# A change to a kernel

A Trainium2 kernel in raw Bass. Each change is traced through the code before it is run; then its result is given, and at the end why.

## The inputs

From the reference program:

~~~python
D_MODEL = 1024
BATCH = 1
SEQ = 128
DEPTH = 2
DEC_BATCH = 1
DEC_SEQ = 512
PAST_LEN = 128
GRID_W = 64
HEAD_DIM = 64
N_HEADS = 8
N_KV_HEADS = 2
ATTN_WIDTH = N_HEADS * HEAD_DIM
KV_WIDTH = N_KV_HEADS * HEAD_DIM
POOL_WIDTH = D_MODEL - ATTN_WIDTH
POOL_WINDOWS = (2, 4, 8, 16)
N_POOL_GROUPS = 4
POOL_GROUP_DIM = POOL_WIDTH // N_POOL_GROUPS
IN_WIDTH = ATTN_WIDTH + 2 * KV_WIDTH + POOL_WIDTH
D_FF = 2816
CONV_WIDTH = 3
Q_BLOCK = 128
ROPE_THETA = 10000.0
EPS = 1e-6
N_MOD = 6
kernel_name = 'hybrid_attn_pool_diffusion_trunk'
_drawn_inputs = setup_inputs
def setup_inputs(seed: int = 0) -> dict:
    key = jax.random.key(seed)
    ks = jax.random.split(key, 24)
    nrm = jax.random.normal
    f32 = jnp.float32
    d = D_MODEL
    return {
        'x_prompt': nrm(ks[0], (BATCH, SEQ, d), f32),
        'x_sample': nrm(ks[1], (DEC_BATCH, DEC_SEQ, d), f32),
        'cache_k': nrm(ks[2], (DEC_BATCH, DEPTH, PAST_LEN, N_KV_HEADS, HEAD_DIM), f32),
        'cache_v': nrm(ks[3], (DEC_BATCH, DEPTH, PAST_LEN, N_KV_HEADS, HEAD_DIM), f32),
        'c': nrm(ks[4], (DEC_BATCH, d), f32),
        'c_ctx': nrm(ks[5], (d,), f32),
        'w_mod': nrm(ks[6], (DEPTH, d, N_MOD * d), f32) * (0.5 * d ** -0.5),
        'b_mod': nrm(ks[7], (DEPTH, N_MOD * d), f32) * 0.01,
        'norm1_g': 1.0 + 0.05 * nrm(ks[8], (DEPTH, d), f32),
        'w_in': nrm(ks[9], (DEPTH, d, IN_WIDTH), f32) * d ** -0.5,
        'q_norm_g': 1.0 + 0.05 * nrm(ks[10], (DEPTH, HEAD_DIM), f32),
        'k_norm_g': 1.0 + 0.05 * nrm(ks[11], (DEPTH, HEAD_DIM), f32),
        'w_pool': nrm(ks[12], (DEPTH, N_POOL_GROUPS, POOL_GROUP_DIM, POOL_GROUP_DIM), f32) * POOL_GROUP_DIM ** -0.5,
        'pool_scale': 1.0 + 0.05 * nrm(ks[13], (DEPTH, POOL_WIDTH), f32),
        'w_out': nrm(ks[14], (DEPTH, d, d), f32) * d ** -0.5,
        'norm2_g': 1.0 + 0.05 * nrm(ks[15], (DEPTH, d), f32),
        'w_up': nrm(ks[16], (DEPTH, d, 2 * D_FF), f32) * d ** -0.5,
        'conv_w': nrm(ks[17], (DEPTH, CONV_WIDTH, 2 * D_FF), f32) * CONV_WIDTH ** -0.5,
        'conv_b': nrm(ks[18], (DEPTH, 2 * D_FF), f32) * 0.01,
        'w_down': nrm(ks[19], (DEPTH, D_FF, d), f32) * D_FF ** -0.5,
        'final_norm_g': 1.0 + 0.05 * nrm(ks[20], (d,), f32),
    }
def setup_inputs(seed=0):
    import zlib
    import numpy as np
    out = dict(_drawn_inputs(seed))
    spreads = {}
    factors = {'cache_k': 8.0,
     'cache_v': 6.665,
     'b_mod': 3.696,
     'q_norm_g': 8.0,
     'pool_scale': 3.926,
     'conv_b': 8.0}
    for name, (base, spread) in spreads.items():
        noise = np.random.default_rng([zlib.crc32(name.encode()), seed]).standard_normal(out[name].shape)
        drawn = base * np.exp(spread * noise) if base else spread * noise
        out[name] = __import__('jax').numpy.asarray(drawn.astype(out[name].dtype))
    for name, factor in factors.items():
        out[name] = (out[name] * factor).astype(out[name].dtype)
    return out
~~~

## The kernel

This version passes the check below. Parts that the changes do not touch are left out, as marked.

~~~python
from contextlib import ExitStack
import numpy as np
import concourse.bass as bass
from concourse import mybir
F32 = mybir.dt.float32
F32R = mybir.dt.float32r
ALU = mybir.AluOpType
ACT = mybir.ActivationFunctionType
AX_X = mybir.AxisListType.X
P = 128
HALF = P // 2
QUAD = 32
# ... lines 13 to 15 left out
WINDOWS = (2, 4, 8, 16)
PAD = max(WINDOWS) // 2
def ds(start, size):
    return bass.ds(start, size)
def shape_constants(n_prompt, n_sample, head_dim):
    ident = np.eye(P, dtype=np.float32)
    block = np.kron(np.eye(P // head_dim), np.ones((head_dim, head_dim))).astype(np.float32)
    ones = np.ones((P, P), np.float32)
    quarter = head_dim // 4
    inv = (np.float32(ROPE_THETA) ** (-np.arange(quarter, dtype=np.float32) / np.float32(quarter))).astype(np.float32)
    t = np.arange(n_sample)
    where = np.stack([t // GRID_W, t % GRID_W]).astype(np.float32)
    d = np.arange(P) % head_dim
    axis, second, freq = d // (2 * quarter), (d // quarter) % 2, d % quarter
    angle = (where[axis] * inv[freq][:, None]).astype(np.float32)
    sign = np.where(second == 1, 1.0, -1.0)[:, None]
    edges = np.ones((len(WINDOWS), 2, 2, PAD), np.float32)
    for g, w in enumerate(WINDOWS):
        for s, n in enumerate((n_prompt, n_sample)):
# ... lines 35 to 43 stand in the diff
    DEPTH, D, IN_WIDTH = w_in.shape
    TP, TS = x_prompt.shape[1], x_sample.shape[1]
    T = TP + TS
    HALF_T = T // 2
# ... lines 48 to 50 left out
    NPOOL = w_pool.shape[1]
    AW = D - NPOOL * P
# ... lines 53 to 55 left out
    NK = D // P
    NT = T // P
# ... lines 58 to 61 left out
    N_MOD = 6
    SCALE = float(HD) ** -0.5
    assert TP == P and TS % P == 0 and KV == P and PAST == P and NF % NG == 0 and HALF_T % 2 == 0
# ... lines 65 to 68 left out
    IN_U, IN_K, IN_V, IN_Q = 0, NPOOL, NPOOL + 1, NPOOL + 2
    IN_COLUMN = [AW + 2 * KV + P * g for g in range(NPOOL)] + [AW, AW + KV] + [P * t for t in range(NQ)]
# ... lines 71 to 80 left out
    THIRD = [t + 2 for L in range(DEPTH) for t in (tile_in(L), tile_up(L, 0))]
# ... lines 82 to 84 left out
    with ExitStack() as ctx:
        def sb(name, shape, dt=F32, at=ctx):
            return at.enter_context(nc.sbuf_tensor(name, shape, dt))
        def sem(name):
            return ctx.enter_context(nc.semaphore(name))
        x = sb("x", [P, NK, T])
        w_raw = sb("w_raw", [P, 2, FG, P])
        w_hi = sb("w_hi", [P, 2, FG, P], F32R)
# ... lines 93 to 103 stand in the diff
        cond = sb("cond", [P, 2, NK])
        eps = sb("eps", [P, 2])
        wp = sb("wp", [P, NPOOL, P])
        past = sb("past", [P, 2, P])
# ... lines 108 to 111 left out
        v_feat = sb("v_feat", [P, T])
        prob = [sq[:, 0, :], sq[:, 1, :], v_feat[:, :]]
        small = sb("small", [P, 3, 4])
        rtok = sb("rtok", [P, NT])
# ... lines 116 to 121 stand in the diff
            with ExitStack() as own:
                xin = sb("xin", [P, NT, D], at=own)
                rows = sb("rows", [P, DEPTH, 3, P], at=own)
                cond_rows = sb("cond_rows", [2 * NK, P], at=own)
                N_FIRST = 6
                w_first = sb("w_first", [P, N_FIRST, 2 * D], at=own)
# ... lines 128 to 130 left out
            with ExitStack() as own:
# ... lines 132 to 137 left out
                rope = sb("rope", [P, 2, TS], at=own)
# ... lines 139 to 141 left out
                U_W = U_S + TS + PAD
                u = sb("u", [P, NPOOL, U_W], at=own)
# ... lines 144 to 151 left out
        with ExitStack() as own:
            yout = sb("yout", [P, NT, D], at=own)
            yf = sb("yf", [P, 2, T], at=own)
        pair = [ctx.enter_context(nc.psum_tensor(f"pair{i}", [P, 2 * 512], F32)) for i in range(4)]
        LIN0 = 512 - HALF_T
        lin = [pair[i][:, LIN0:LIN0 + T] for i in range(4)]
        MODP = 832
        V_BMOD, V_CONVB, V_N1, V_N2, V_PS, V_QG, V_KG = (0, 0), (0, 48), (0, 92), (0, 100), (0, 108), (0, 112), (0, 113)
# ... lines 160 to 163 left out
        def v(L, place, i, n=1):
            return vec[:, L, place[0], ds(place[1] + i, n)]
        s_const, s_rows, s_x = sem("const_loaded"), sem("rows_loaded"), [sem(f"x_loaded{b}") for b in range(5)]
        s_crow = sem("cond_rows_loaded")
        s_vec_t, s_vec = sem("vec_transposed"), sem("vec_ready")
        s_cond, s_eps = sem("cond_ready"), sem("eps_ready")
        s_xt, s_xe, s_xe_dve = sem("x_transposed"), sem("x_evacuated"), sem("x_evacuated_by_vector")
        s_c32, s_c32z = sem("cond_columns_ready"), sem("cond_columns_cleared")
        s_frow, s_ft = sem("first_rows_copied"), sem("first_transposed")
        s_xhat = sem("x_scaled")
        s_raw = [sem(f"w_loaded{i}") for i in range(2)]
        s_whi, s_wlo = sem("w_hi_ready"), sem("w_lo_ready")
        s_lin, s_free = sem("lin_done"), sem("lin_free")
        s_gain, s_mfirst = sem("gain_ready"), sem("first_used")
# ... lines 178 to 183 stand in the diff
        s_qsq, s_qst, s_qsd, s_qrs = sem("qk_squared"), sem("qk_stat"), sem("qk_std"), sem("qk_rstd_ready")
        s_nrq, s_kn, s_shuf = sem("rq_negated"), sem("key_normed"), sem("qk_shuffled")
        s_rp, s_qk = sem("rope_part"), sem("qk_ready")
        s_vf, s_vt, s_val, s_pkt, s_pk = sem("v_copied"), sem("v_transposed"), sem("values_ready"), sem("past_transposed"), sem("past_key_ready")
        s_kt, s_kout = sem("new_key_transposed"), sem("new_key_copied")
        s_past, s_wp = sem("past_loaded"), sem("w_pool_loaded")
        s_out = sem("outputs_written")
        s_upad, s_u, s_tree, s_tstep, s_pooled = sem("pads_cleared"), sem("u_ready"), sem("window_sums"), sem("tree_step"), sem("pooled")
        s_pm, s_phi, s_plo = sem("pool_mixed"), sem("pool_hi"), sem("pool_lo")
        s_qs_hi, s_qs, s_ks_hi, s_ks = sem("query_hi"), sem("query_split"), sem("key_hi"), sem("keys_split")
        s_first, s_const0 = [sem(f"first_loaded{i}") for i in range(8)], sem("ident_loaded")
        s_s, s_max, s_neg, s_exp, s_rec, s_prob = sem("scores_done"), sem("max_ready"), sem("neg_max_ready"), sem("exp_done"), sem("reciprocal_ready"), sem("prob_ready")
        s_pt, s_pte, s_o, s_ohi, s_olo = sem("prob_transposed"), sem("prob_t_ready"), sem("head_done"), sem("o_hi"), sem("o_lo")
        s_ctr, s_tap, s_silu = sem("conv_centre"), sem("conv_tap"), sem("silu_ready")
        s_act, s_ahi, s_alo = sem("act_ready"), sem("act_hi_ready"), sem("act_lo_ready")
        s_y, s_yt, s_ye, s_yn = sem("y_gained"), sem("y_transposed"), sem("y_copied"), sem("y_normed")
        block = ctx.enter_context(nc.Block())
        w_in_v = [w_in[L].rearrange("(k p) n -> p k n", p=P) for L in range(DEPTH)]
        w_out_v = [w_out[L].rearrange("(k p) n -> p k n", p=P) for L in range(DEPTH)]
        w_up_v = [w_up[L].rearrange("(k p) n -> p k n", p=P) for L in range(DEPTH)]
        w_down_v = [w_down[L].rearrange("(k p) n -> p k n", p=P) for L in range(DEPTH)]
        def unit(C, k):
            return (C - 2) * NK + k
        def mlp_chunks(L, g):
            first = L * N_MOD + 5 + 3 * g
            return [C if C < DEPTH * N_MOD else None for C in range(first, first + 3)]
        def o_bank(pos):
            return pair[3][:, (pos % 2) * 512:(pos % 2) * 512 + NQ * P].rearrange("p (t c) -> p t c", t=NQ)
# ... lines 212 to 217 left out
        def e_of(n):
            return E_TILE.index(n) if n in E_TILE else None
# ... lines 220 to 224 left out
        def _(sp):
# ... lines 226 to 229 left out
            def load_mod(C, k, s):
                if C is None:
                    return
                if not isinstance(k, int) or unit(C, k) >= 2:
                    sp.wait_ge(s_macc, 2 * k + (2 * unit(C, 0) - 2))
                L, ch = C // N_MOD, C % N_MOD
                sp.dma_start(mod_raw[:, s, :], w_mod[L, ds(k * P, P), ch * D:(ch + 1) * D]).then_inc(s_mraw[s], 16)
            def load_first(k):
                if k >= N_FIRST:
                    sp.wait_ge(s_mfirst, k - N_FIRST + 1)
                sp.dma_start(w_first[:, k % N_FIRST, :], w_mod[0, k * P:(k + 1) * P, 0:2 * D]).then_inc(s_first[k], 16)
# ... lines 241 to 246 left out
            sp.dma_start(ident, consts[:, 0:P]).then_inc(s_const0, 16)
# ... lines 248 to 256 left out
            sp.dma_start(cst[:, P:n_const], consts[:, P:n_const]).then_inc(s_const, 16)
# ... lines 258 to 260 left out
            for L in range(DEPTH):
# ... lines 262 to 298 left out
                for g in range(NG):
                    A, B, C = mlp_chunks(L, g)
# ... lines 301 to 335 left out
            sp.wait_ge(s_out, 16 * (NT + 2 * DEPTH))
        @block.gpsimd
        def _(pool):
# ... lines 339 to 344 left out
            def add_squares(i, m):
# ... lines 346 to 350 left out
                pool.tensor_tensor(ssum[:, :], ssum[:, :], sq_slot(m), ALU.add).then_inc(s_ss, 1)
# ... lines 352 to 354 left out
            for L in range(DEPTH):
                if L > 0:
                    pool.wait_ge(s_lin, tile_in(L))
                else:
                    pool.wait_ge(s_mfirst, NK)
                    pool.wait_ge(s_sd, 1)
                    pool.wait_ge(s_xt, NK)
                    pool.wait_ge(s_vec, DEPTH)
# ... lines 363 to 368 left out
                for g in range(NPOOL):
                    pool.wait_ge(s_u, 2 * (L * NPOOL + g + 1))
                    src, lo, hi = u[:, g, :], 0, U_W
                    for r in range(g + 1):
# ... lines 373 to 375 left out
                        if r == 0 and L * NPOOL + g > 0:
                            pool.wait_ge(s_pooled, L * NPOOL + g)
                        if r > 0:
                            pool.wait_ge(s_tstep, done)
                        pool.tensor_tensor(dst[:, lo:hi], src[:, lo - left:hi - left], src[:, lo + right:hi + right],
                                           ALU.add).then_inc(s_tstep, 1)
# ... lines 382 to 388 left out
                for e in range(NE):
# ... lines 390 to 397 left out
                    pool.tensor_tensor(tgt, tgt, rope[:, 1, :], ALU.add).then_inc(s_qk, 1)
# ... lines 399 to 418 left out
        def _(act_e):
            def hi(n, s, nk):
# ... lines 421 to 423 left out
                act_e.activation(w_hi[:, s, 0:nk, :], w_raw[:, s, 0:nk, :], ACT.Copy).then_inc(s_whi, 1)
            def slot_loads(n, s):
                return n // 2 + 1 if isinstance(n, int) else (n - s) // 2 + 1
            def hi_third(n, nk, w):
                act_e.wait_ge(s_raw[0], 16 * slot_loads(n, 0))
                act_e.activation(w[:, 0:nk, :], w_raw[:, 0, 0:nk, :], ACT.Copy).then_inc(s_whi, 1)
            def hi_at(base, i, s, nk):
                act_e.wait_ge(s_raw[s], 16 * (i + (base // 2 + 1)))
                act_e.wait_ge(s_lin, 2 * i + (base + s - 1))
                act_e.activation(w_hi[:, s, 0:nk, :], w_raw[:, s, 0:nk, :], ACT.Copy).then_inc(s_whi, 1)
# ... lines 434 to 440 left out
            def std(i):
                act_e.wait_ge(s_stat, i)
                act_e.activation(rtok[:, :], pair[3][:, 0:NT], ACT.Sqrt, bias=eps[:, 0:1], scale=1.0 / D).then_inc(s_sd, 1)
            def norm(i, L, which):
                std(i)
                act_e.wait_ge(s_mod, L * N_MOD + 3 * which + 1)
                for k in range(NK):
                    for ci, a, b in SEG:
                        act_e.wait_ge(s_nt, 2 * (i * NK + k) + 1 + ci)
                        act_e.activation(in_hi[:, k, a:b], norm_t[:, k % 2, a:b], ACT.Identity,
                                         bias=mod[:, L, 3 * which, ci, k:k + 1]).then_inc(s_hhi, 1)
            for src, at, n, t in ((b_mod, 0, 48, 0), (conv_b, 48, 44, 0), (norm1_g, 92, NK, 0), (norm2_g, 100, NK, 0),
                                  (pool_scale, 108, NPOOL, 0)):
# ... lines 454 to 456 left out
            act_e.activation(cond_cols[:, :, 0:2], pair[2][0:P, 0:2 * NK].rearrange("p (c k) -> p k c", c=2),
                             ACT.Silu).then_inc(s_c32, 1)
            act_e.activation(cond[:, :, :].rearrange("p a b -> p (a b)"), pair[2][0:P, 0:2 * NK], ACT.Silu).then_inc(s_cond, 1)
# ... lines 460 to 466 left out
            for L in range(DEPTH):
                act_e.dma_start(rows[44:44 + NK, L, 2, :], final_norm_g.rearrange("(r c) -> r c", c=P)).then_inc(s_rows, 16)
            for b in range(NT):
                act_e.wait_ge(s_x[b], 16)
                if b >= 2:
# ... lines 472 to 483 stand in the diff
                    ins = act_e.activation(vec[:, L, t, 0:N_ROWS[t]], pair[2][:, t * P:t * P + N_ROWS[t]], ACT.Copy)
                ins.then_inc(s_vec, 1)
            hi(0, 0, NK)
            act_e.wait_ge(s_mfirst, NK)
            act_e.activation(first_rows, pair[0][:, 0:512], ACT.Copy).then_inc(s_frow, 1)
            hi(1, 1, NK)
            act_e.wait_ge(s_gain, 1)
            act_e.wait_ge(s_mod, 2)
            for k in range(NK):
                act_e.wait_ge(s_xhat, k + 1)
                for ci, a, b in SEG:
                    act_e.activation(in_hi[:, k, a:b], xhat[:, k, a:b], ACT.Identity,
                                     scale=gain[:, 0, 0, ci, k:k + 1],
                                     bias=mod[:, 0, 0, ci, k:k + 1]).then_inc(s_hhi, 1)
            for L in range(DEPTH):
# ... lines 499 to 501 left out
                def k_std():
                    act_e.wait_ge(s_qst, L * NE + 1)
                    act_e.activation(k_rstd[:, :], lin[3], ACT.Sqrt, bias=eps[:, 0:1], scale=1.0 / HD).then_inc(s_qsd, 1)
                def q_std():
                    act_e.wait_ge(s_qst, (L + 1) * NE)
                    act_e.activation(rq[:, 0, :], pair[3][:, 0:NQ * NT * 2], ACT.Sqrt, bias=eps[:, 1:2],
                                     scale=1.0 / (HD * SCALE ** 2)).then_inc(s_qsd, 1)
                def q_hi(e):
                    act_e.wait_ge(s_qk, L * NE + e + 1)
                    for i in range(2):
                        a = i * HALF
                        act_e.activation(q_st[a:a + HALF, 2 * (e - 1) + i, :], qk[a:a + HALF, e % 3, :],
                                         ACT.Copy).then_inc(s_qs_hi, 1)
                for n in range(N_IN):
# ... lines 516 to 518 left out
                    if e is not None:
# ... lines 520 to 529 left out
                        if e == 0:
                            act_e.activation(qk[:, 0, :], lin[n % 2], ACT.Copy).then_inc(s_free, 1)
                        else:
                            act_e.activation(qk[:, e % 3, :], lin[n % 2], ACT.Copy, scale=v(L, V_QG, 0)).then_inc(s_free, 1)
                    elif n == IN_V:
                        act_e.activation(v_feat[:, :], lin[n % 2], ACT.Copy).then_inc(s_free, 1)
# ... lines 536 to 539 left out
                    if n == IN_Q + 1:
# ... lines 541 to 544 left out
                        act_e.activation(val[:, :, :], pair[2][:, 0:T].rearrange("p (t c) -> p t c", t=NT),
                                         ACT.Copy).then_inc(s_val, 1)
                        act_e.activation(keys[:, TP:TP + PAST], pair[2][:, T:T + P], ACT.Copy).then_inc(s_pk, 1)
                        act_e.wait_ge(s_val, L + 1)
# ... lines 549 to 551 left out
                        for g in range(KV // HD):
                            for a in (g * HALF, (1 - g) * HALF):
                                act_e.activation(k_hi[a:a + HALF, g, :], keys[g * HALF:(g + 1) * HALF, :],
                                                 ACT.Copy).then_inc(s_ks_hi, 1)
                    if n == IN_Q + 2:
                        act_e.wait_ge(s_kt, L + 1)
                        act_e.activation(k_out[:, :], pair[2][:, T:T + P], ACT.Copy).then_inc(s_kout, 1)
# ... lines 559 to 563 left out
                for g in range(NPOOL):
                    act_e.wait_ge(s_pm, L * NPOOL + g + 1)
# ... lines 566 to 570 left out
                for i in range(NU + 4):
                    if i < NU:
# ... lines 573 to 579 left out
                        act_e.activation(prob[i % 3][:, 0:nkeys], lin[i % 2][:, 0:nkeys], ACT.Exp,
                                         bias=small[:, i % 3, 0:1], scale=rq_of(0, i),
                                         accum_out=small[:, i % 3, 1:2]).then_inc(s_exp, 1)
                    if 2 <= i < NU + 2:
# ... lines 584 to 588 left out
                        act_e.activation(prob_place[j % 4][:, 0:nkeys], pair[2][:, 0:nkeys], ACT.Copy).then_inc(s_pte, 1)
                    if i >= 4 and (i - 3) % NH == 0:
# ... lines 591 to 593 left out
                        act_e.activation(in_hi[:, 0:NQ, b * P:(b + 1) * P], o_bank(pos), ACT.Copy).then_inc(s_ohi, 1)
# ... lines 595 to 603 left out
                for g in range(NG):
                    def up_iter(j, nxt, nk, L=L, g=g):
                        n = (L * NG + g) * FG + j
                        base = tile_up(L, g)
                        for s in range(2):
# ... lines 609 to 614 left out
                            act_e.activation(conv[:, s, :], up_result(g, j, s), ACT.Identity, bias=v(L, V_CONVB, s * NF + g * FG + j),
# ... lines 616 to 632 left out
                    last = g == NG - 1 and L == DEPTH - 1
                    down = tile_down(L, g)
                    for m in range(NK):
                        N = down + m
                        act_e.wait_ge(s_lin, N + 1)
                        if N + 2 < DEPTH * PER_LAYER:
                            hi(N + 2, m % 2, FG if m + 2 < NK else NK)
                        if g == NG - 1:
                            squares(2 * L + 2, upd_down(L, g) + m + 1, m)
                            if L == DEPTH - 1:
                                if m >= 2:
                                    act_e.wait_ge(s_yt, m - 1)
                                act_e.activation(yf[:, m % 2, :], x[:, m, :], ACT.Copy,
                                                 scale=v(0, V_FIN, m)).then_inc(s_y, 1)
            std(2 * DEPTH)
        @block.vector
        def _(dve):
            def y_copy(m):
                dve.wait_ge(s_yt, m + 1)
                dve.tensor_copy(yout[:, :, m * P:(m + 1) * P],
                                pair[2 + m % 2][:, 0:T].rearrange("p (t c) -> p t c", t=NT)).then_inc(s_ye, 1)
# ... lines 654 to 668 left out
            def mod_unit(C, k, s, conds=(0, 1)):
                if C is None:
                    return
                half = k // 2 if isinstance(k, int) else (k - s) // 2
                mod_unit_at(C, k, s, half, isinstance(k, int) and k == 0, conds)
            def mod_unit_at(C, k, s, half, first, conds=(0, 1)):
                if C is None:
# ... lines 676 to 682 stand in the diff
                                          ALU.mult).then_inc(s_macc, 1)
                    else:
                        dve.wait_ge(s_macc, 2 * k + (2 * unit(C, 0) + ci - 1))
# ... lines 686 to 707 stand in the diff
                    for ci in range(2):
                        ins = dve.scalar_tensor_tensor(out=gain[:, L, ch // 3, ci, :], in0=mod[:, L, ch, ci, :],
                                                       scalar=1.0, in1=v(L, (V_N1, V_N2)[ch // 3], 0, NK),
                                                       op0=ALU.add, op1=ALU.mult)
                    ins.then_inc(s_gain, 1)
            def norm(i, L, which):
                dve.wait_ge(s_sd, i + 1)
                dve.reciprocal(rtok[:, :], rtok[:, :]).then_inc(s_rstd, 1)
                dve.wait_ge(s_bc, i + 1)
                dve.wait_ge(s_gain, 2 * L + which + 1)
                for k in range(NK + 1):
                    if k < NK:
                        for ci, a, b in SEG:
                            if k >= 2:
                                dve.wait_ge(s_h, 2 * (i * NK + k - 2) + 1 + ci)
                            dve.scalar_tensor_tensor(out=norm_t[:, k % 2, a:b], in0=x[:, k, a:b],
                                                     scalar=gain[:, L, which, ci, k:k + 1], in1=lin[3][:, a:b],
                                                     op0=ALU.mult, op1=ALU.mult).then_inc(s_nt, 1)
                    if k > 0:
                        for ci, a, b in SEG:
                            dve.wait_ge(s_hhi, 2 * (i * NK + k - 1) + 1 + ci)
                            dve.scalar_tensor_tensor(out=in_lo[:, k - 1, a:b], in0=norm_t[:, (k - 1) % 2, a:b],
                                                     scalar=mod[:, L, 3 * which, ci, k - 1:k],
                                                     in1=in_hi[:, k - 1, a:b].bitcast(F32),
                                                     op0=ALU.add, op1=ALU.subtract).then_inc(s_h, 1)
            def residual(N, s, L, ch, m):
                dve.wait_ge(s_lin, N + 1)
                for ci, a, b in SEG:
                    ins = dve.scalar_tensor_tensor(out=x[:, m, a:b], in0=lin[s][:, a:b],
# ... lines 737 to 754 stand in the diff
            for C in range(2):
                mod_finish(C)
            lo(1, 1, NK)
            dve.wait_ge(s_gain, 1)
            dve.wait_ge(s_mod, 2)
            for k in range(NK):
# ... lines 761 to 763 left out
                for ci, a, b in SEG:
                    dve.tensor_scalar(sq[:, k % 2, a:b], xhat[:, k, a:b], gain[:, 0, 0, ci, k:k + 1],
                                      mod[:, 0, 0, ci, k:k + 1], ALU.mult, ALU.add).then_inc(s_nt, 1)
                for ci, a, b in SEG:
                    dve.wait_ge(s_hhi, 2 * k + 1 + ci)
                    dve.wait_ge(s_nt, 2 * k + 1 + ci)
                    dve.tensor_tensor(in_lo[:, k, a:b], sq[:, k % 2, a:b], in_hi[:, k, a:b].bitcast(F32),
                                      ALU.subtract).then_inc(s_h, 1)
            for L in range(DEPTH):
                if L > 0:
                    norm(2 * L, L, 0)
                def k_norm():
                    dve.wait_ge(s_qsd, 2 * L + 1)
                    dve.reciprocal(k_rstd[:, :], k_rstd[:, :]).then_inc(s_qrs, 1)
                    dve.wait_ge(s_qrs, 2 * L + 1)
                    dve.wait_ge(s_free, L * (N_IN - NPOOL) + 1)
# ... lines 780 to 784 left out
                def q_recip():
                    dve.wait_ge(s_qsd, 2 * L + 2)
                    dve.reciprocal(rq[:, 0, :], rq[:, 0, :]).then_inc(s_qrs, 1)
                    dve.wait_ge(s_qrs, 2 * L + 2)
                    dve.tensor_scalar(rq[:, 1, :], rq[:, 0, :], -1.0, None, ALU.mult).then_inc(s_nrq, 1)
                def shuffle(e):
                    E = L * NE + e
                    if e > 0:
                        dve.wait_ge(s_free, L * (N_IN - NPOOL) + E_TILE[e] - IN_K + 1)
# ... lines 794 to 804 left out
                def window_end(g):
                    dve.wait_ge(s_tree, 4 * (L * NPOOL + g + 1))
                    for at, n in ((U_P, TP), (U_S, TS)):
# ... lines 808 to 811 left out
                def pool_low(g):
                    dve.wait_ge(s_phi, L * NPOOL + g + 1)
# ... lines 814 to 817 left out
                for n in range(N_IN):
                    N = tile_in(L) + n
                    dve.wait_ge(s_lin, N + 1)
                    if n < NPOOL:
# ... lines 822 to 825 left out
                        dve.tensor_copy(u[:, n, U_S:U_S + TS], src[:, TP:T]).then_inc(s_u, 1)
                    lo(N + 2, n % 2, NK)
                    if e_of(n - 1) is not None:
# ... lines 829 to 831 left out
                    if 2 <= n < 2 + NPOOL:
                        window_end(n - 2)
                    if n == IN_Q + 1:
                        for g in range(KV // HD):
                            for i, a in enumerate((g * HALF, (1 - g) * HALF)):
                                dve.wait_ge(s_ks_hi, (L * 2 + g) * 2 + 1)
                                own = slice(g * HALF, (g + 1) * HALF)
                                dve.tensor_tensor(k_lo[a:a + HALF, g, :], keys[own, :], k_hi[own, g, :].bitcast(F32),
                                                  ALU.subtract).then_inc(s_ks, 1)
                    if n in (IN_Q + 2, IN_Q + 3):
# ... lines 842 to 847 stand in the diff
                        shuffle(NQ)
                    if g == 1:
                        q_recip()
                q_low(3)
                if L == 0:
                    mod_finish(2)
                for i in range(NU + 1):
                    if i < NU:
# ... lines 856 to 858 left out
                        dve.tensor_reduce(small[:, i % 3, 3:4], lin[i % 2][:, 0:nkeys], AX_X, ALU.max).then_inc(s_max, 1)
# ... lines 860 to 866 left out
                    if i > 0:
# ... lines 868 to 870 left out
                        dve.reciprocal(small[:, j, 2:3], small[:, j, 1:2]).then_inc(s_rec, 1)
# ... lines 872 to 874 left out
                    if i == 2:
                        q_low(NQ)
                    if 5 <= i and (i - 4) % NH == 0:
                        o_low(L, (i - 4) // NH - 1)
# ... lines 879 to 884 stand in the diff
                    if m == 0:
                        dve.wait_ge(s_mod, L * N_MOD + 3)
                    residual(N, m % 2, L, 2, m)
                    lo(N + 2, m % 2, NK)
                    if L == 0 and m == 1:
                        mod_finish(3)
# ... lines 891 to 896 stand in the diff
                for g in range(NG):
                    base = tile_up(L, g)
                    A, B, C = mlp_chunks(L, g)
                    def up_iter(j, nxt, nk, chunk=None, j0=0, L=L, g=g, base=base):
                        n = (L * NG + g) * FG + j
                        for s in range(2):
                            dve.wait_ge(s_ctr, 2 * n + s + 1)
                            tap = 4 * (2 * n + s)
                            for r, (t, sh) in enumerate(((0, -1), (2, 1))):
                                for ci, a, b in SEG:
                                    d0, d1 = (a + 1, b) if sh < 0 else (a, b - 1)
                                    if r == 1:
                                        dve.wait_ge(s_tap, tap + ci + 1)
                                    ins = dve.scalar_tensor_tensor(
                                        out=conv[:, s, d0:d1], in0=up_result(g, j, s)[:, d0 + sh:d1 + sh],
                                        scalar=v(L, V_TAP[t], s * NF + g * FG + j), in1=conv[:, s, d0:d1],
                                        op0=ALU.mult, op1=ALU.add).then_inc(s_tap, 1)
                            if isinstance(nxt, int):
                                lo(nxt + s, s, nk)
                            else:
                                lo(2 * j + (base + 2 + s), s, nk)
                            mod_unit_at(chunk, 2 * j + (s - 2 * j0), s, j - j0, isinstance(j, int) and j == j0 and s == 0)
                    up_iter(0, base + 2, NK, A)
# ... lines 920 to 930 stand in the diff
                    down = tile_down(L, g)
                    dve.wait_ge(s_mod, (L + 1) * N_MOD)
                    for m in range(NK):
                        residual(down + m, m % 2, L, 5, m)
                        if down + m + 2 < DEPTH * PER_LAYER:
                            lo(down + m + 2, m % 2, FG if m + 2 < NK else NK)
# ... lines 937 to 942 stand in the diff
                            y_copy(m - 1)
            y_copy(NK - 1)
            dve.wait_ge(s_sd, 2 * DEPTH + 1)
            dve.reciprocal(rtok[:, :], rtok[:, :]).then_inc(s_rstd, 1)
            dve.wait_ge(s_rstd, 2 * DEPTH + 1)
            dve.wait_ge(s_ye, NK)
            for b in range(NT):
                dve.tensor_scalar(yout[:, b, :], yout[:, b, :], rtok[:, b:b + 1], None, ALU.mult).then_inc(s_yn, 1)
        @block.tensor
        def _(pe):
# ... lines 953 to 960 left out
            def linear(n, s, nk, rhs_hi, rhs_lo, dst=None, wait_k=None, order=None):
                pe.wait_ge(s_wlo, n + 1)
                order = list(order or range(nk))
                for k in order:
                    if wait_k is not None:
                        wait_k(k)
                    ins = split_matmul(lin[s] if dst is None else dst, s, k, rhs_hi, rhs_lo, k, k == order[0], k == order[-1])
# ... lines 968 to 994 left out
            def stat(i, between=None):
                pe.wait_ge(s_ss, i * (NK - 1))
                if i % 2 == 1:
                    pe.wait_ge(s_olo, (i // 2 + 1) * NT)
                for part, squares in enumerate((ssum[:, :], sq[:, (NK - 1) % 2, :])):
                    if part == 1:
                        if between is not None:
                            between()
                        pe.wait_ge(s_sq, i * NK)
                    for b in range(NT):
                        ins = pe.matmul(pair[3][:, b:b + 1], squares[:, b * P:(b + 1) * P], ones[:, 0:1],
                                        start=part == 0 and b == 0, stop=part == 1, skip_group_check=True)
                ins.then_inc(s_stat, 1)
            def spread(i):
                pe.wait_ge(s_rstd, i + 1)
                for b in range(NT):
                    for lo_, hi_ in ((0, HALF_T), (HALF_T, T)):
                        a, e = max(b * P, lo_), min((b + 1) * P, hi_)
                        if a < e:
# ... lines 1014 to 1034 stand in the diff
                    pe.wait_ge(s_ye, m - 1)
                for b in range(NT):
                    ins = pe.transpose(pair[2 + m % 2][:, b * P:(b + 1) * P], yf[:, m % 2, b * P:(b + 1) * P], ident)
                ins.then_inc(s_yt, 1)
# ... lines 1039 to 1041 left out
            def mod_first(k):
                pe.wait_ge(s_first[k], 16)
                for j in range(4):
                    ins = pe.matmul(pair[0][j * QUAD:(j + 1) * QUAD, 0:512], cond_cols[:, k, :],
                                    w_first[:, k % N_FIRST, j * 512:(j + 1) * 512], start=k == 0, stop=k == NK - 1)
                ins.then_inc(s_mfirst, 1)
            pe.wait_ge(s_const0, 16)
            pe.wait_ge(s_crow, 16 * 2)
# ... lines 1050 to 1088 stand in the diff
                    for hf in range(2):
                        a = hf * HALF_T
                        ins = pe.matmul(lin[3][:, a:a + HALF_T], head_ones, sq[:, E % 2, a:a + HALF_T], start=True, stop=True)
                else:
                    if E % NE == 1:
                        pe.wait_ge(s_qsd, 2 * (E // NE) + 1)
                    for b in range(NT):
                        c = ((E % NE - 1) * NT + b) * 2
                        ins = pe.matmul(pair[3][:, c:c + 2], sq[:, E % 2, b * P:(b + 1) * P], head_ones[:, 0:P:HD],
                                        start=True, stop=True)
                ins.then_inc(s_qst, 1)
            for L in range(DEPTH):
                if L == 0:
                    pe.wait_ge(s_mod, 2)
# ... lines 1103 to 1106 left out
                for n in range(3, N_IN):
                    if n - 2 < IN_K:
                        pe.wait_ge(s_u, 2 * (L * NPOOL + n - 1))
                    else:
                        pe.wait_ge(s_free, L * (N_IN - NPOOL) + n - 1 - IN_K)
                    linear(tile_in(L) + n, n % 2, NK, in_hi, in_lo)
                    if n > 0 and e_of(n - 1) is not None:
                        q_stat(L * NE + e_of(n - 1))
                    if n == IN_Q:
                        pe.wait_ge(s_free, L * (N_IN - NPOOL) + IN_V - IN_K + 1)
                        pe.wait_ge(s_past, 32 * (L + 1))
                        for b in range(NT):
                            pe.transpose(pair[2][:, b * P:(b + 1) * P], v_feat[:, b * P:(b + 1) * P], ident)
                        pe.transpose(pair[2][:, T:T + P], past[:, 0, :], ident).then_inc(s_vt, 1)
                    if n == IN_Q + 2:
                        pe.wait_ge(s_pk, L + 1)
# ... lines 1123 to 1128 stand in the diff
                        pe.wait_ge(s_free, L * (N_IN - NPOOL) + N_IN - 1 + g - IN_K)
                    else:
                        pe.wait_ge(s_plo, L * NPOOL + g - 1)
                    d = lin[g % 2]
# ... lines 1133 to 1135 left out
                    pe.matmul(d[:, HALF_T:T], wp[:, g, :], u[:, g, U_S + cut:U_S + TS], start=True,
# ... lines 1137 to 1139 left out
                if L == 0:
                    mod_reduce(2)
                def scores(i):
                    b, h = UNITS[i]
                    un = L * NU + i
                    if i < 2:
                        pe.wait_ge(s_plo, L * NPOOL + NPOOL - 1 + i)
# ... lines 1147 to 1156 left out
                def transpose_prob(i):
# ... lines 1158 to 1161 left out
                    else:
                        pe.wait_ge(s_val, L + 1)
                        pe.wait_ge(s_kout, L + 1)
                    for kt in range(1 if UNITS[i][0] == 0 else NT):
                        ins = pe.transpose(pair[2][:, kt * P:(kt + 1) * P], prob[i % 3][:, kt * P:(kt + 1) * P], ident)
                    ins.then_inc(s_pt, 1)
                def weigh_pair(i):
# ... lines 1169 to 1180 left out
                    for kt in range(nkt):
                        vv = val[:, 0, g * HD:(g + 1) * HD] if b == 0 else \
                            past[:, 1, g * HD:(g + 1) * HD] if kt == 0 else val[:, kt, g * HD:(g + 1) * HD]
                        for side in range(2):
                            ins = pe.matmul(pair[3][side * HALF:(side + 1) * HALF, c:c + P], vv,
# ... lines 1186 to 1211 left out
                for g in range(NG):
                    base = tile_up(L, g)
                    A, B, C = mlp_chunks(L, g)
# ... lines 1215 to 1218 left out
                    if g == 0:
                        pe.wait_ge(s_xupd, upd_out(L) + NK)
                        linear_pair(base, NK, in_hi, in_lo, *h_wait(2 * L + 1))
                        pe.wait_ge(s_mod, L * N_MOD + 5)
# ... lines 1223 to 1256 left out
            pe.wait_ge(s_sd, 2 * DEPTH + 1)
# ... lines 1258 to 1260 left out
def kernel(**inputs):
# ... lines 1262 to 1270 left out
    db, ds_, _ = inputs['x_sample'].shape
# ... lines 1272 to 1282 left out
~~~

## The check

Each version is built for the chip and then run in the instruction-level simulator with its race detector on. The run must end, and the outputs must be finite and agree with the reference within bounds. A version can fail by a data race, a semaphore race, a deadlock, NaN or inf, wrong values, a read of memory that it has not written, or a refusal by the build. The simulator fills memory that was never written with NaN and refuses most reads of bytes that still belong to an earlier tile.

## Change 1, to the kernel above

~~~diff
--- before.py
+++ after.py
@@ -35,9 +35,10 @@
             at = np.concatenate([np.arange(PAD), np.arange(n - PAD, n)])
             count = np.clip(at + w - w // 2, 0, n) - np.clip(at - w // 2, 0, n)
             edges[g, s] = (w / count).reshape(2, PAD)
+    fold = np.tile(np.eye(QUAD), (P // QUAD, P // QUAD))
     return np.concatenate([
         ident, block, ones, np.cos(angle), (np.sin(angle) * sign),
-        np.broadcast_to(edges.reshape(1, -1), (P, edges.size))], axis=1).astype(np.float32)
+        np.broadcast_to(edges.reshape(1, -1), (P, edges.size)), fold], axis=1).astype(np.float32)
 def build(nc, x_prompt, x_sample, cache_k, cache_v, c, c_ctx, w_mod, b_mod, norm1_g, w_in,
           q_norm_g, k_norm_g, w_pool, pool_scale, w_out, norm2_g, w_up, conv_w, conv_b,
           w_down, final_norm_g, consts, y_prompt, y_sample, new_k, new_v):
@@ -93,11 +94,13 @@
         w_lo = sb("w_lo", [P, 2, FG, P], F32R)
         mod_raw = sb("mod_raw", [P, 2, D])
         mod_acc = sb("mod_acc", [P, 2, D])
+        mod_part = sb("mod_part", [P, 2, D // QUAD])
         n_const = consts.shape[1]
         cst = sb("cst", [P, n_const])
         ident, head_ones, ones = (cst[:, i * P:(i + 1) * P] for i in range(3))
         cos, sin = (cst[:, 3 * P + i * TS:3 * P + (i + 1) * TS] for i in range(2))
-        edge = cst[:, 3 * P + 2 * TS:n_const].rearrange("p (g s e c) -> p g s e c", g=NPOOL, s=2, e=2)
+        fold = cst[:, n_const - P:n_const]
+        edge = cst[:, 3 * P + 2 * TS:n_const - P].rearrange("p (g s e c) -> p g s e c", g=NPOOL, s=2, e=2)
         vec = sb("vec", [P, DEPTH, 3, P])
         mod = sb("mod", [P, DEPTH, N_MOD, 2, NK])
         gain = sb("gain", [P, DEPTH, 2, 2, NK])
@@ -116,6 +119,7 @@
         rq = sb("rq", [P, 2, NQ * NT * 2])
         cond_cols = mod_acc[:, 0, 0:NK * QUAD].rearrange("p (k r) -> p k r", k=NK)
         first_rows = mod_acc[:, 1, 0:512]
+        XE_SCALAR, XE_VECTOR = [4, 6], [0, 1, 2, 3, 5, 7]
         with ExitStack() as inputs:
             in_hi = sb("in_hi", [P, NK, T], F32R, at=inputs)
             in_lo = sb("in_lo", [P, NK, T], F32R, at=inputs)
@@ -178,6 +182,7 @@
         s_xsq = sem("x_squares_summed")
         s_mraw = [sem(f"mod_loaded{i}") for i in range(2)]
         s_macc, s_mred, s_mod = sem("mod_accumulated"), sem("mod_reduced"), sem("mod_ready")
+        s_mpart = sem("mod_part_summed")
         s_xupd, s_sq, s_ss, s_ss0 = sem("x_updated"), sem("squares_ready"), sem("squares_summed"), sem("sum_cleared")
         s_stat, s_sd, s_rstd, s_bc = sem("stat_done"), sem("std_ready"), sem("rstd_ready"), sem("rstd_spread")
         s_nt, s_hhi, s_h = sem("normed"), sem("h_hi_ready"), sem("h_ready")
@@ -472,12 +477,12 @@
                     act_e.wait_ge(s_xsq, b - 1)
                 act_e.activation(mod_raw[:, b % 2, :], xin[:, b, :],
                                  ACT.Square, accum_out=rtok[:, b:b + 1]).then_inc(s_xsq, 1)
+            for k in XE_SCALAR:
+                act_e.wait_ge(s_xt, k + 1)
+                act_e.activation(x[:, k, :], pair[2 + k % 2][:, 0:T], ACT.Copy).then_inc(s_xe, 1)
             act_e.wait_ge(s_eps, 2)
             act_e.wait_ge(s_xsq, NT)
             act_e.activation(rtok[:, :], rtok[:, :], ACT.Sqrt, bias=eps[:, 0:1], scale=1.0 / D).then_inc(s_sd, 1)
-            for k in range(0, NK, 2):
-                act_e.wait_ge(s_xt, k + 1)
-                act_e.activation(x[:, k, :], pair[2][:, 0:T], ACT.Copy).then_inc(s_xe, 1)
             for L in range(DEPTH):
                 act_e.wait_ge(s_vec_t, L + 2)
                 for t in range(3):
@@ -676,7 +681,7 @@
                     return
                 dve.wait_ge(s_mraw[s], 16 * half + 16 * (unit(C, 0) // 2 + 1))
                 if first and C > 2:
-                    dve.wait_ge(s_mred, C - 2)
+                    dve.wait_ge(s_mpart, C - 2)
                 for ci in conds:
                     if first:
                         dve.tensor_scalar(mod_acc[:, ci, :], mod_raw[:, s, :], cond[:, ci, 0:1], None,
@@ -686,22 +691,33 @@
                         dve.scalar_tensor_tensor(out=mod_acc[:, ci, :], in0=mod_raw[:, s, :],
                                                  scalar=cond[:, ci, ds(k, 1)], in1=mod_acc[:, ci, :],
                                                  op0=ALU.mult, op1=ALU.add).then_inc(s_macc, 1)
+            def mod_part_sums(C):
+                if C is None:
+                    return
+                dve.wait_ge(s_macc, 2 * unit(C, NK))
+                if C > 2:
+                    dve.wait_ge(s_mred, C - 2)
+                dve.tensor_reduce(mod_part[:, :, :].rearrange("p i b -> p (i b)"),
+                                  mod_acc[:, :, :].rearrange("p i (b r) -> p (i b) r", r=QUAD), AX_X, ALU.add,
+                                  apply_transpose=True).then_inc(s_mpart, 1)
             def mod_finish(C):
                 if C is None:
                     return
                 L, ch = C // N_MOD, C % N_MOD
                 if C < 2:
                     dve.wait_ge(s_ft, 1)
-                else:
-                    dve.wait_ge(s_mred, C - 1)
-                for ci in range(2):
-                    if C < 2:
+                    for ci in range(2):
                         sums = pair[1][:, 0:512].rearrange("p (t j r) -> p j t r", t=4, j=4)[:, 2 * C:2 * C + 2, :, ci]
                         ins = dve.tensor_tensor(mod[:, L, ch, ci, :].rearrange("p (j t) -> p j t", j=2), sums,
                                                 v(L, V_BMOD, ch * NK, NK).rearrange("p (j t) -> p j t", j=2), ALU.add)
-                    else:
-                        sums = pair[2][:, MODP + ci * NK:MODP + (ci + 1) * NK]
-                        ins = dve.tensor_tensor(mod[:, L, ch, ci, :], sums, v(L, V_BMOD, ch * NK, NK), ALU.add)
+                else:
+                    dve.wait_ge(s_mred, C - 1)
+                    for r in range(P // QUAD):
+                        rows_ = slice(r * QUAD, (r + 1) * QUAD)
+                        sums = pair[2][rows_, MODP:MODP + 2 * D // QUAD].rearrange("p (i k r) -> p i k r", i=2, r=P // QUAD)
+                        bias = vec[rows_, L, V_BMOD[0], V_BMOD[1] + ch * NK:V_BMOD[1] + (ch + 1) * NK]
+                        ins = dve.tensor_tensor(mod[rows_, L, ch, :, :], sums[:, :, :, r],
+                                                bias.rearrange("p (o k) -> p o k", o=1).to_broadcast([QUAD, 2, NK]), ALU.add)
                 ins.then_inc(s_mod, 1)
                 if ch % 3 == 1:
                     dve.wait_ge(s_mod, C + 1)
@@ -737,18 +753,17 @@
                                                    scalar=mod[:, L, ch, ci, m:m + 1], in1=x[:, m, a:b],
                                                    op0=ALU.mult, op1=ALU.add)
                 ins.then_inc(s_xupd, 1)
-            for k in range(1, NK, 2):
+            for k in XE_VECTOR:
                 dve.wait_ge(s_xt, k + 1)
-                dve.tensor_copy(x[:, k, :], pair[3][:, 0:T]).then_inc(s_xe_dve, 1)
-                if k == 3:
-                    dve.wait_ge(s_sd, 1)
-                    dve.reciprocal(rtok[:, :], rtok[:, :]).then_inc(s_rstd, 1)
+                dve.tensor_copy(x[:, k, :], pair[2 + k % 2][:, 0:T]).then_inc(s_xe_dve, 1)
+            dve.wait_ge(s_sd, 1)
+            dve.reciprocal(rtok[:, :], rtok[:, :]).then_inc(s_rstd, 1)
             dve.wait_ge(s_bc, 1)
             for k in range(NK):
-                if k % 2 == 0:
-                    dve.wait_ge(s_xe, k // 2 + 1)
+                if k in XE_SCALAR:
+                    dve.wait_ge(s_xe, XE_SCALAR.index(k) + 1)
                 else:
-                    dve.wait_ge(s_xe_dve, k // 2 + 1)
+                    dve.wait_ge(s_xe_dve, XE_VECTOR.index(k) + 1)
                 dve.tensor_tensor(xhat[:, k, :], x[:, k, :], lin[3], ALU.mult).then_inc(s_xhat, 1)
             dve.wait_ge(s_vec, 1)
             lo(0, 0, NK)
@@ -842,6 +857,8 @@
                         q_low(n - IN_Q - 1)
                     for k in units_at.get(n, ()):
                         mod_unit(2, k, k % 2)
+                    if L == 0 and n == 5:
+                        mod_part_sums(2)
                 for g in range(NPOOL):
                     pool_low(g)
                     if g == 0:
@@ -879,6 +896,8 @@
                     if L == 0 and i % 2 == 0 and 4 <= i < 4 + 4 * NK:
                         k = i // 4 - 1
                         mod_unit(3, k, k % 2, (i % 4 // 2,))
+                    if L == 0 and i == 4 + 4 * NK:
+                        mod_part_sums(3)
                 o_low(L, NT - 1)
                 for m in range(N_OUT):
                     N = tile_out(L) + m
@@ -891,6 +910,8 @@
                     if L == 0 and 1 <= m <= 4:
                         for s in range(2):
                             mod_unit(4, 2 * (m - 1) + s, s)
+                    if L == 0 and m == 4:
+                        mod_part_sums(4)
                     if L == 0 and m == NK - 1:
                         mod_finish(4)
                 norm(2 * L + 1, L, 1)
@@ -920,11 +941,13 @@
                     up_iter(1, base + 4, NK, A)
                     with dve.Fori(2, 4) as j:
                         up_iter(j, None, NK, A)
+                    mod_part_sums(A)
                     up_iter(4, base + 10, NK)
                     mod_finish(A)
                     up_iter(5, base + 12, NK, B, 5)
                     with dve.Fori(6, 9) as j:
                         up_iter(j, None, NK, B, 5)
+                    mod_part_sums(B)
                     up_iter(9, base + 20, NK)
                     mod_finish(B)
                     up_iter(FG - 1, base + 2 * FG, FG)
@@ -937,6 +960,8 @@
                         if 1 <= m <= 4:
                             for s in range(2):
                                 mod_unit(C, 2 * (m - 1) + s, s)
+                        if m == 4:
+                            mod_part_sums(C)
                         if m == NK - 1:
                             mod_finish(C)
                         if L == DEPTH - 1 and g == NG - 1 and m > 0:
@@ -1014,21 +1039,21 @@
                             ins = pe.matmul(lin[3][:, a:e], rtok[:, b:b + 1].to_broadcast([P, P]),
                                             ident[:, a - b * P:e - b * P], start=True, stop=True)
                 ins.then_inc(s_bc, 1)
-            def mod_reduce(C, part=None):
+            def mod_reduce(C):
                 if C is None:
                     return
-                if part != 1:
-                    pe.wait_ge(s_macc, 2 * unit(C, NK))
-                    pe.wait_ge(s_mod, C)
-                for r in range(2 * NK) if part is None else range(part * NK, (part + 1) * NK):
-                    ins = pe.matmul(pair[2][:, MODP + r:MODP + r + P], mod_acc[:, r // NK, (r % NK) * P:(r % NK + 1) * P],
-                                    ones, start=True, stop=True)
-                if part != 0:
-                    ins.then_inc(s_mred, 1)
+                pe.wait_ge(s_mpart, C - 1)
+                pe.wait_ge(s_mod, C)
+                pe.matmul(pair[2][:, MODP:MODP + 2 * D // QUAD], fold, mod_part[:, :, :].rearrange("p i b -> p (i b)"),
+                          start=True, stop=True).then_inc(s_mred, 1)
+            def keep_busy(n):
+                for _ in range(n):
+                    pe.matmul(pair[2][:, 0:P], ident, ones, start=True, stop=True)
             def norm_stat(i, C):
-                stat(i, lambda: mod_reduce(C, 0))
-                mod_reduce(C, 1)
+                stat(i, lambda: mod_reduce(C))
+                keep_busy(3)
                 spread(i)
+                keep_busy(8)
             def y_transpose(m):
                 pe.wait_ge(s_y, m + 1)
                 if m >= 2:
@@ -1050,39 +1075,44 @@
             pe.transpose(pair[2][:, 0:2 * NK], cond_rows[:, :], ident[0:2 * NK, 0:2 * NK]).then_inc(s_vec_t, 1)
             pe.wait_ge(s_c32, 1)
             pe.wait_ge(s_cond, 1)
+            def x_emptied(k):
+                if k in XE_SCALAR:
+                    pe.wait_ge(s_xe, XE_SCALAR.index(k) + 1)
+                else:
+                    pe.wait_ge(s_xe_dve, XE_VECTOR.index(k) + 1)
             for k in range(NK):
                 if k >= 2:
-                    if k % 2 == 0:
-                        pe.wait_ge(s_xe, k // 2)
-                    else:
-                        pe.wait_ge(s_xe_dve, k // 2)
+                    x_emptied(k - 2)
                 for b in range(NT):
                     if k == 0:
                         pe.wait_ge(s_x[b], 16)
                     ins = pe.transpose(pair[2 + k % 2][:, b * P:(b + 1) * P], xin[:, b, k * P:(k + 1) * P], ident)
                 ins.then_inc(s_xt, 1)
-            mod_first(0)
+                if k == 4:
+                    mod_first(0)
+            mod_first(1)
             N_ROW_DMAS = 5 + 4 + 3 + DEPTH
             pe.wait_ge(s_rows, 16 * N_ROW_DMAS)
             for L in range(DEPTH):
                 if L == 0:
-                    pe.wait_ge(s_xe, NK // 2)
+                    x_emptied(NK - 2)
                 else:
                     pe.wait_ge(s_vec, L)
                 for t in range(3):
                     ins = pe.transpose(pair[2][:, t * P:t * P + N_ROWS[t]], rows[0:N_ROWS[t], L, t, :],
                                        ident[0:N_ROWS[t], 0:N_ROWS[t]])
                 ins.then_inc(s_vec_t, 1)
-                if L == 0:
-                    mod_first(1)
-            pe.wait_ge(s_xe_dve, NK // 2)
+            x_emptied(NK - 1)
             spread(0)
+            pe.wait_ge(s_vec, DEPTH)
             for k in range(2, NK):
                 mod_first(k)
+                keep_busy((5, 5, 5, 5, 8, 2)[k - 2])
             pe.wait_ge(s_frow, 1)
             for t in range(4):
                 ins = pe.transpose(pair[1][:, t * P:(t + 1) * P], first_rows[:, t * P:(t + 1) * P], ident)
             ins.then_inc(s_ft, 1)
+            keep_busy(7)
             def q_stat(E):
                 pe.wait_ge(s_qsq, E + 1)
                 if E % NE == 0:
@@ -1123,6 +1153,8 @@
                         pe.wait_ge(s_kn, L + 1)
                         pe.transpose(pair[2][:, T:T + P], keys[:, 0:P], ident).then_inc(s_kt, 1)
                 pe.wait_ge(s_wp, 16 * (L + 1))
+                pe.wait_ge(s_val, L + 1)
+                keep_busy(15)
                 for g in range(NPOOL):
                     pe.wait_ge(s_pooled, L * NPOOL + g + 1)
                     if g < 2:
~~~

### Trace

1. Hunks in order.
   - `fold` [128,128] is appended to the constants. SBUF `mod_part` [P,2,32] is added, and `edge` now ends at `n_const - P`.
   - The split lists `XE_SCALAR` and `XE_VECTOR` and semaphore `s_mpart` are new.
   - ACT now evacuates x tiles 4 and 6 before its Sqrt.
   - DVE: `mod_unit_at` waits on `s_mpart`. `mod_part_sums` is added, and `mod_finish` works per quadrant. DVE evacuates x tiles 0,1,2,3,5,7.
   - `mod_part_sums` calls are placed at n=5, i=36, m=4, and in the up and down loops.
   - PE: `mod_reduce` becomes one matmul. `keep_busy` writes `pair[2][:, 0:P]`. The x transposes are resynchronised, and `mod_first` moves.

2. Constants and space. The columns were 384 + 2·512 + 64 = 1472 and are now 1600. `fold` is columns 1472:1600, and `edge` is 1408:1472, which is 64 = 4·2·2·8. Growth is 512 B plus 256 B per partition. The full total cannot be formed, and the growth is small.

3. Is the new reduction right?
   - `mod_acc` is viewed as [128, 64, 32]. With 32×32 block transposes, `mod_part[32q+a, b]` is the sum over quadrant q of column 32b+a.
   - `fold[k,m]` is 1 where k and m agree mod 32, so the matmul gives each row m the full sum of column 32b + m%32.
   - Channel 128k + 32r + a has b = 4k+r, which is what `"p (i k r)"` with r=4 and `sums[:, :, :, r]` read.
   - Shapes: sums [32,2,8], bias [32,8] broadcast to [32,2,8], out `mod[rows_, L, ch]` [32,2,8]. All partitions start at 0/32/64/96.
   - There is only one PSUM input. The Trainium skill gives VectorE a 32×32 block transpose, but does not say how a reduce combines with it. The shapes fit that reading.

4. PSUM place. The matmul covers columns 832:896 of `pair[2]`, inside the second bank (512:1024), with 64 fp32 outputs. It is a single start/stop group. The old sequence reached column 975 of the same bank.

5. Semaphore chain by hand.
   - C=2: sums wait `s_macc` 16 and raise `s_mpart` to 1. PE waits `s_mpart` 1 and `s_mod` 2, then raises `s_mred` to 1. `mod_finish(2)` waits 1 and raises `s_mod` to 3.
   - C=3: `mod_unit` first waits `s_mpart` 1. Sums wait `s_macc` 32 and `s_mred` 1, so `mod_part` is not overwritten before PE has read it. PE waits `s_mpart` 2 and `s_mod` 3.
   - C=11: sums wait `s_macc` 160 and `s_mred` 9; PE waits `s_mpart` 10. Numbers and order agree.

6. Do sums ever precede their units?
   - C=3: the last half unit is i=34 (k=7, cond 1), and the sums are at i=36 ≤ NU=40.
   - C=4 and C: m=1..4 give k=0..7, and sums follow at m=4.
   - A: j=0..3 gives k=0..7, then the sums. B: j=5..8 likewise.
   - C=2: sums sit at n=5, and the table `units_at` is left out, so its last n is not shown.

7. Does PE's `mod_reduce` in `norm_stat` hang? It sits between stat parts and waits on sums issued at m=4. DVE's `mod_finish` at m=7 comes after that, and residual 7 precedes it. PE needs squares only up to tile 6 for part 0. There is no cycle.

8. x evacuation.
   - PE: k=2 waits `s_xe_dve` 1, k=3 waits 2, k=4 waits 3, k=5 waits 4, k=6 waits `s_xe` 1 (tile 4), k=7 waits `s_xe_dve` 5 (tile 5).
   - DVE no longer waits `s_sd` inside its copies. ACT needs `s_xt` 5 and 7 before its Sqrt, and both are reachable.
   - The vec transposes wait for tile 6 (`s_xe` 2). `spread(0)` into `pair[3]` waits for tile 7 (`s_xe_dve` 6) and then `s_rstd` 1.
   - The consumers of x use the matching indices. No printed wait asks `s_xe` for the old count of 4.

9. `mod_first(0)` after k=4 writes `pair[0]`, and its `s_c32`, `s_cond` and `s_first[0]` waits precede it. The order 0, 1, 2… is kept, so `start=k==0` holds.

10. Does `keep_busy` hit a bank under a reader? It writes columns 0:128, in `pair[2]`'s first bank.
   - Initial phase: ACT's vec copies of `pair[2]` are closed by `pe.wait_ge(s_vec, DEPTH)`. Tile copies 0, 2, 4, 6 are closed by `x_emptied`, and the cond reads by `s_c32` and `s_cond`.
   - Before pooling: ACT's val copy reads 0:640, closed by `pe.wait_ge(s_val, L + 1)`. The later `k_out` copy reads 640:768, which is the other bank.
   - In `norm_stat`: odd i has `s_olo` for all tiles, which lies after the probability copies. For even i the up results were consumed before the down tiles, whose residuals read `lin[0]` and `lin[1]`. `mod_finish` may read the second bank at the same time, and that bank is separate.

11. Does its `start=True` clear another group's bits? No group is open in that first bank at any call. The later transposes and linears there are issued on the same PE queue, and matmuls complete in order.

12. What does `keep_busy` read? `ident` is covered by `s_const0`. `ones` is loaded by the second constants DMA, `cst[:, P:n_const]` with `s_const`.
   - The first read of `ones` is now right after `mod_first(2)`, earlier than before. No printed PE line there waits on `s_const`.
   - PE's earlier readers (`head_ones` in `q_stat`) must have an ordering somewhere in left-out lines: PE's head, its helpers, the four lines after `pe.wait_ge(s_mod, 2)`, or lines of an engine that PE waits for.
   - If it comes only after this read, this read races with the DMA. The printed lines do not decide it.

13. Neighbours on DVE. The reduce waits for `s_macc` before reading `mod_acc`, and the next chunk's first write waits for `s_mpart`. `mod` is written by four ops and signalled on the last, in one FIFO queue, and the gain step waits `s_mod`.

14. Weighing. Arithmetic, counts and banks all close. The riskiest new access is the early read of `ones`, with the position of C=2's sums against `units_at` next. No printed line shows a failure, so the forecast is a pass, with a data race on `ones` as the main alternative.

Verdict before the run: it passes the check (chance of passing: 62 in 100).

### Result

The version read memory that it had not written, or went out of bounds.

~~~text
RuntimeError: Attempt to read data for sbuf tensor cst (id: 13) accessed memory that's uninitialized
~~~

## Trying a fix

Step 12 found it: the uninitialized tensor `cst` (id: 13) is most likely `ones`, read by the first `keep_busy` after `mod_first(2)` without `s_const`. The filler's result is unused, so `ident`, already covered by `s_const0`, can serve as both operands at every call.

~~~diff
--- before.py
+++ after.py
@@ -1049,5 +1049,5 @@
             def keep_busy(n):
                 for _ in range(n):
-                    pe.matmul(pair[2][:, 0:P], ident, ones, start=True, stop=True)
+                    pe.matmul(pair[2][:, 0:P], ident, ident, start=True, stop=True)
             def norm_stat(i, C):
                 stat(i, lambda: mod_reduce(C))
~~~

Every `keep_busy` now reads only columns 0:128 of `cst`, which `pe.wait_ge(s_const0, 16)` covers before the first call. No count, wait, bank or space changes, so a deadlock on the second constants load cannot arise. What remains is what the early stop may have hidden: the position of chunk 2's sums against `units_at`, the transposing reduce, and fillers over `pair[2]` readers in left-out lines. A pass is more likely than not. Chance of passing: 77 in 100.

The patched version passed the check.

The run confirms that `ident` in place of `ones` removes the unwritten read; the patched version was not run on a chip. The patch cures the fault: each filler now reads only columns whose load has completed, with no new wait and all fillers kept. It gives up only the second operand of a discarded product. A wait on `s_const` before the first filler is not shown to be a cure: the loads queued ahead of it are partly left out.

## Why change 1 failed

A read must be ordered after the DMA that loads its own columns, here by its own engine's wait or through another engine's, even when its result is discarded. The rule comes from the message and the code. Before the change, the printed PE readers of `ones` and `head_ones` came later, after `pe.wait_ge(s_mod, 2)`; the line that orders them after the second load is not printed.

On a chip the product could be stale garbage, but by the code nothing reads it. Later `start=True` matmuls or transposes overwrite `pair[2][:, 0:P]` before any reader, so only the checker objects (not run).

The trace in hindsight. Step 12 found the exact read and noted that no printed PE line there waits on `s_const`. It then said "The printed lines do not decide it", and step 14 let it go as "No printed line shows a failure".

What was assumed is that an unseen wait might come early enough. The calls from `pe.wait_ge(s_const0, 16)` to `mod_first(2)` are printed, and none of them waits on `s_const`. `ident` has its own DMA and its own semaphore, which lets PE start before the rest of `cst` has landed, and an earlier wait on `s_const` at PE's head would defeat that split. That evidence made a missing wait the likelier reading. It was no proof, because lines at PE's head and in the engines that PE waits for are left out.

Step 12 also foresaw only a race with the DMA, and step 14 repeated "data race on `ones`". Here the DMA had not landed at the read, and the check reported a read of unwritten memory.

Step 4's "reached column 975" is off by one: the old last column was 832 + 15 + 127 = 974. Step 2 is wrong too: 4·2·2·8 is 128, not 64. The columns were 384 + 1024 + 128 = 1536 and are now 1664, `edge` is 1408:1536 and `fold` is 1536:1664, so step 14's "Arithmetic, counts and banks all close" does not hold for the arithmetic. The slices are taken from `n_const`, so this slip did not cause the failure. The counts in steps 5 and 8 hold.

To carry over. When filler matmuls are added early in a kernel, check each operand slice against the DMA and semaphore that load it, even if the result is discarded. When a tensor is loaded in two pieces, each read must be ordered after the load of every piece that it touches.
